# A change to a kernel

A Trainium2 kernel in Tile. Each change is traced through the code before it is run; then its result is given, and at the end why.

## The inputs

From the reference program:

~~~python
D_MODEL = 1024
BATCH = 1
SEQ = 256
DEPTH = 1
CHUNK = 64
Q_BLOCK = 128
HEAD_DIM = 64
D_MIX = D_MODEL
SB_HEADS = 8
SB_WIDTH = SB_HEADS * HEAD_DIM
RW_WIDTH = D_MIX - SB_WIDTH
RW_HEADS = RW_WIDTH // HEAD_DIM
DECAY_LORA = 64
AAA_LORA = 64
GATE_LORA = 128
RW_PROJ = 3 * RW_WIDTH + DECAY_LORA + AAA_LORA + GATE_LORA
PROJ_WIDTH = 3 * SB_WIDTH + RW_PROJ
D_FF = 2816
FFN_HALF = 0.5
RMS_EPS = 1e-6
LNX_EPS = 64e-5
GRID_W = 64
CTX_LEN = 256
EPS = 1e-6
N_HEADS = 8
HEAD_DIM_2 = D_MODEL // 16
QK_W = N_HEADS * 2 * HEAD_DIM_2
V_W = N_HEADS * 2 * HEAD_DIM_2
ATTN_SCALE = HEAD_DIM_2 ** -0.5
ROT_FREQS = HEAD_DIM_2 // 4
ROPE_BASE = 10000.0
LAMBDA_STD = 0.1
F_GROUPS = 4
F_GROUP_DIM = D_MODEL // 8
F_W = F_GROUPS * F_GROUP_DIM
Q_OFF = 0
K_OFF = Q_OFF + QK_W
V_OFF = K_OFF + QK_W
F_OFF = V_OFF + V_W
GA_OFF = F_OFF + F_W
GF_OFF = GA_OFF + D_MODEL
PROJ_W = GF_OFF + D_MODEL
N_GROUPS = 4
EXPERTS_PER_GROUP = 4
N_EXPERTS = N_GROUPS * EXPERTS_PER_GROUP
def setup_inputs(seed=0):
    out = dict(first_inputs(seed))
    for name, value in second_inputs(seed + 1).items():
        if name != "x":
            out[name + "_2"] = value
    return out
def setup_inputs(seed=0):
    import zlib
    import numpy as np
    out = dict(_drawn_inputs(seed))
    spreads = {}
    factors = {'sb_q_norm': 3.624,
     'sb_k_norm': 3.914,
     'rw_w2': 5.597,
     'rw_a0': 3.681,
     'rw_k_k': 4.615,
     'rw_k_a': 3.308,
     'rw_ln_w': 3.91,
     'rw_ln_b': 8.0,
     'norm_ffn2': 3.319,
     'b_mod_2': 3.524,
     'norm1_g_2': 8.0,
     'norm2_g_2': 6.545,
     'lam_q1_2': 64.0,
     'lam_k1_2': 64.0,
     'lam_q2_2': 5.192,
     'lam_k2_2': 4.702,
     'subln_g_2': 8.0,
     'b_router_group_2': 8.0,
     'b_router_expert_2': 8.0,
     'final_g_2': 8.106}
    for name, (base, spread) in spreads.items():
        noise = np.random.default_rng([zlib.crc32(name.encode()), seed]).standard_normal(out[name].shape)
        drawn = base * np.exp(spread * noise) if base else spread * noise
        out[name] = __import__('jax').numpy.asarray(drawn.astype(out[name].dtype))
    for name, factor in factors.items():
        out[name] = (out[name] * factor).astype(out[name].dtype)
    return out
~~~

## The kernel

This version passes the check below. Parts that the changes do not touch are left out, as marked.

~~~python
import itertools
import math
from contextlib import ExitStack
import numpy as np
import concourse.bass as bass
import concourse.tile as tile
from concourse import mybir
F32 = mybir.dt.float32
F32R = mybir.dt.float32r
I32 = mybir.dt.int32
AF = mybir.ActivationFunctionType
OP = mybir.AluOpType
AX = mybir.AxisListType
PSUM = bass.MemoryType.PSUM
T, D, FF = 256, 1024, 2816
EPS = 1e-6
KAP = math.exp(-0.5)
BIG = 1024.0
LAM_INIT = 0.8 - 0.6 * math.exp(0.0)
VEC = {}
_n = 0
for _k, _w in (("n1", 8), ("nm", 8), ("n2", 8), ("g1n", 8), ("g2n", 8), ("sbq", 1), ("sbk", 1),
# ... lines 23 to 26 left out
NV = _n
def constants():
# ... lines 29 to 64 left out
    for cc in (c1, c):
        off, parts, o = {}, [], 0
        for k, v in cc.items():
            v = np.asarray(v, np.float32)
            off[k] = (o, v.shape[1])
            o += v.shape[1]
            parts.append(v)
        out.append((np.ascontiguousarray(np.concatenate(parts, 1)), off))
    return out
(CST1, OFF1), (CST2, OFF2) = constants()
CFG = dict(
    w={"c": 21.4, "z": 6.45, "t": 3.54, "x": 0.93, "u": 0.77, "p": 1.74, "q": 5.56, "e": 7, "a": 3.58,
       "v": 0.58, "o": 2.14, "g": 16.23, "m0": 0.93, "m": 4.02, "ss": 1.8, "prep": 20, "nt": 27.85, "c2": 1.01,
       "od": 1.94, "gp": 8.5, "gb": 1.04, "vx": 0.63, "vu": 0.93, "ot": 2.37, "lo": 0.49, "lm": 1.64,
       "xv": 0.31, "tf": 3.04},
    hp=100, hot={"r": 100, "c": 50, "w": 100, "a": 50},
    nm=17, m1=4,
    order=("sssssssssssssssssssssssssssssssssrrssssPrrrrrrrsrrrrrVrrrrrrrrrrrvvvvvvvvvvvvrvrvrvrvGarvrvvrvarrvrr"
           "rrrrrabbrrrrrrrbmCWrrrrmmaammabbbamaababbabrrmmambbrrarrmmarrbrampmbbpppaambmpppppaabbcwwwwbmwwwwbmw"
           "wwwmmmmccwwwwrrmmcccwwCwWmmcrrccccrrmccrrrrrcmmcmmccrgggrmmrrrmcrrccccrrgrrccrrcmrrrrcmcgwrrcGcrrrcr"
           "ccrcrcgrmccrcccgccccwwccccccccccccwwwwwwwwwwwwwwwwwww"),
    raw=4, hi=3, fp=1, f0=(1, 0), mi=13, ri=5, hn=(9, 11),
    ffn={"4": 16, "2": 11, "1": 2, "m": 12},
    mid={"r4": 9, "r2": 6, "r1": 7, "rm": 16, "v4": 3, "s4": 6, "sm": 6, "gm": 4, "m2": 2, "mm": 2, "pm": 4, "cm": 4, "c1": 2},
    blk={"4": 9, "2": 5, "1": 7, "m": 25}, att={"4": 6, "2": 9},
    moe={"4": 4, "xe": 2, "oh": 2, "h": 3, "1": 2, "m": 16}, raws=(5, 4, 4))
class Stop(Exception):
    pass
def body(tc, I, out, dbg=None, stop=None, R=None):
    nc = tc.nc
    es = ExitStack()
    with es:
        try:
            _body(tc, nc, es, I, out, dbg or {}, stop, dict(CFG, **(R or {})))
        except Stop:
            pass
def _body(tc, nc, es, I, out, dbg, stop, R):
    pool = lambda name, bufs, **k: es.enter_context(tc.tile_pool(name=name, bufs=bufs, **k))
# ... lines 103 to 107 left out
    split = hs.enter_context(tc.tile_pool(name="split", bufs=1, reuse_waits="tile"))
    ph = ExitStack()
    es.enter_context(ph)
    PE, ACT, DVE, POOL = nc.tensor, nc.scalar, nc.vector, nc.gpsimd
    P = {"s": "", "tag": {"a": "s", "b": "s", "p": "r", "g": "r"}, "ps": 0, "n": 0, "n2": 0, "busy": False}
    gens, prio = {}, {}
    def phase(name):
        ph.close()
        P["pool"] = ph.enter_context(tc.tile_pool(name=name, bufs=1, reuse_waits="tile"))
        P["psum"] = ph.enter_context(tc.tile_pool(name="ps" + name, bufs=1, space=PSUM, reuse_waits="tile"))
        P["pairs"] = name == "mid"
        P["b"] = R[name]
        return P["pool"]
    def a4(name, dt=F32):
        return P["att"].tile([128, 1024], dt, name=name, tag="a4", bufs=R["att"]["4"])
    def a2(name, dt=F32):
        return P["att"].tile([128, 512], dt, name=name, tag="a2", bufs=R["att"]["2"])
    def alloc(kind, w, name, dt, tag=None):
        if kind == "2" and P.get("ffn2"):
            return a2(name, dt)
        t = (P["tag"].get(P["s"], P["s"]) if tag is None else tag) + kind
        if t not in P["b"]:
            t = kind
        return P["pool"].tile([128, w], dt, name=name, tag="k" + t, bufs=P["b"][t])
    def t4(name, dt=F32, tag=None):
        return alloc("4", 1024, name, dt, tag)
    def t2(name, dt=F32, tag=None):
        return alloc("2", 512, name, dt, tag)
    def t1(name, dt=F32, tag=None):
        return alloc("1", 256, name, dt, tag)
    def sm(name, w=16):
        assert w <= 32
        return alloc("m", 32, name, F32, None)[:, :w]
    def pa(name):
        t = pp.tile([128, 512], F32, name=name, tag="A", bufs=4)
        return t
    def pc(name, t):
        t = P["psum"].tile([128, 1024], F32, name=name, tag=t, bufs=1)
        return t
    def grab(keep=0):
        while len(P["free"]) <= keep:
            yield True
        return P["free"].pop()
    def pc2(name, t=None):
        if t is None:
            P["n2"] += 1
            t = "CD"[P["n2"] % 2]
        if P["pairs"]:
            t = pc(name, t)
            return [t[:, 0:512], t[:, 512:1024]]
        return [P["psum"].tile([128, 512], F32, name=name, tag=f"{t}{n}", bufs=1) for n in range(2)]
    def start(key, g, off=None):
        gens[key], prio[key] = g, None if off is None else tc.cur_priority + off
    def step(key, n=None):
        s0, p0 = P["s"], tc.cur_priority
        P["s"] = key
        if prio[key] is not None:
            tc.cur_priority = prio[key]
        run(gens[key], n)
        P["s"] = s0
        if prio[key] is not None:
            prio[key] = tc.cur_priority
            tc.cur_priority = p0
    def f32(ap):
        return ap.bitcast(F32)
    def dump(name, ap):
        if name in dbg:
            nc.gpsimd.dma_start(dbg[name], ap)
    def tables(name):
        tc.keep_in_program_order(ACT.preload_act_table_set(name + "_and_others"))
    def mark(name):
        if stop == name:
            raise Stop()
    mm = PE.matmul
    def mm3(o, l, r, first, last):
        mm(o, l[0], r[0], start=first, stop=False)
        mm(o, l[0], r[1], start=False, stop=False)
        mm(o, l[1], r[0], start=False, stop=last)
    nraw = [0]
    def raw_tile():
        return st.tile([128, 2048], F32, name="raw", tag="raw", bufs=R["raw"])
    def load_rows(src, k):
        n, i = R["raws"], nraw[0] % sum(R["raws"])
        if i < n[0]:
            raw = P["raw1"].tile([128, 2048], F32, name="rawa", tag="rawa", bufs=n[0])
        elif i < n[0] + n[1]:
            raw = raw_tile()
        else:
            raw = P["raw2"].tile([128, 2048], F32, name="rawb", tag="rawb", bufs=n[2])
        nraw[0] += 1
        nc.sync.dma_start(raw, src.rearrange("(p k) n -> p (k n)", k=k))
        return raw
    def load(src, nk, n, parts=1):
        raw = raw_tile()
        rv, sv = raw[:, :nk * n].rearrange("p (k n) -> p k n", k=nk), src.rearrange("(k p) n -> p k n", p=128)
        m = nk // parts
        for i in range(parts):
            nc.sync.dma_start(rv[:, m * i:m * i + m], sv[:, m * i:m * i + m])
        return raw
    def split_w(raw, i, sub=None, later=False):
        hi, lo = (split.tile([128, 1024], F32R, name=n, tag=n, bufs=R["hi"]) for n in ("hi", "lo"))
        r = raw[:, 1024 * i:1024 * i + 1024]
        with tc.high_priority(R["hp"] if P["ps"] else 1):
            ACT.activation(hi, r, AF.Copy)
            low = lambda: (sub or DVE).tensor_tensor(lo, r, f32(hi), op=OP.subtract)
            if not later:
                low()
        return hi, lo, low
    def picker(hl_, n):
        per = 1024 // n
        def w(k):
            s_ = slice(n * (k % per), n * (k % per) + n)
            return hl_[k // per][0][:, s_], hl_[k // per][1][:, s_]
        return w
    def chunk(src, nk, n):
        raw = load(src, nk, n)
        return picker([split_w(raw, i) for i in range(nk * n // 1024)], n)
    def cols(w, c0, n, k0=0, nk=8):
        return chunk(w[k0 * 128:(k0 + nk) * 128, c0:c0 + n], nk, n)
    def fm256(w, c0, h, l, nk=8, wk=None, ps=None):
        wk = wk() if wk else cols(w, c0, 256, 0, nk)
        ps = pa("pj") if ps is None else ps
        for f in range(2):
            for k in range(nk):
                wh, wl = wk(k)
                s_ = slice(128 * f, 128 * f + 128)
                mm3(ps[:, 256 * f:256 * f + 256], (wh[:, s_], wl[:, s_]), (h(k), l(k)), k == 0, k == nk - 1)
        return ps
# ... lines 236 to 240 left out
        ps = pa("pj")
# ... lines 242 to 250 left out
    def proj_tm_steps(w, c0, h, l, ps):
        for kh in range(2):
# ... lines 253 to 256 left out
            for k in range(4):
                K = 4 * kh + k
# ... lines 259 to 266 left out
    def wait(name):
        return -max(R["w"][name], 0.01)
    def follow(streams, order):
        late = []
        def advance(k):
            P["s"] = k
            p0, off = tc.cur_priority, R["hot"].get(k, 0)
            tc.cur_priority = p0 - off
            c = next(streams[k], None)
            tc.cur_priority += off
            return c is not True
        def retry():
            for k in dict.fromkeys(late):
                while k in late and advance(k):
                    late.remove(k)
        for k in order:
            if k.isupper():
                if k.lower() not in late:
                    advance(k.lower())
            elif k in late or not advance(k):
                late.append(k)
            elif late:
                retry()
# ... lines 290 to 298 left out
    def proj_tm(w, c0, h, l, ps, pre=None):
        for kh in range(2):
            wk = pre[kh]() if pre else cols(w, c0, 512, 4 * kh, 4)
            for k in range(4):
                K = 4 * kh + k
                wh, wl = wk(k)
                for b in range(2):
                    s = slice(128 * b, 128 * b + 128)
                    mm(ps[b], h(K)[:, s], wh, start=K == 0, stop=False)
                    mm(ps[b], h(K)[:, s], wl, start=False, stop=False)
                    mm(ps[b], l(K)[:, s], wh, start=False, stop=K == 7)
            yield
    def last3(wk, lh, ps, first, last):
        for b in range(len(ps)):
            for n in range(2):
                s_ = slice(512 * n, 512 * n + 512)
                for f in range(2):
                    wh, wl = wk(f)
                    mm3(ps[b][n], lh(f, b), (wh[:, s_], wl[:, s_]), first and f == 0, last and f == 1)
    def down256(w, j, lh, ps, first, last, by_block=False):
# ... lines 319 to 332 left out
    def yield_value(g):
        while True:
            try:
                next(g)
            except StopIteration as e:
                return e.value
    def run(g, n=None):
        k = 0
        while n is None or k < n:
            try:
                next(g)
            except StopIteration:
                return False
            k += 1
        return True
    c1 = cp.tile([128, CST1.shape[1]], F32, name="c1")
    vec = cp.tile([128, NV], F32, name="vec")
    C = lambda k: c1[:, OFF1[k][0]:OFF1[k][0] + OFF1[k][1]]
    V = lambda k, i=0, n=1: vec[:, VEC[k][0] + i:VEC[k][0] + i + n]
    x = []
    nc.sync.dma_start(vec, I["vecs"])
    for b in range(2):
        xb = cp.tile([128, D], F32, name=f"x{b}")
# ... lines 356 to 358 left out
    ones = cp.tile([128, 128], F32, name="ones")
    POOL.memset(ones, 1.0)
    ident = cp.tile([128, 128], F32, name="ident")
    POOL.affine_select(out=ident, in_=ones, pattern=[[1, 128]], compare_op=OP.is_equal, fill=0.0, base=0,
                       channel_multiplier=-1)
    H = [cp.tile([128, 1024], F32R, name=f"H{i}") for i in range(4)]
    K4 = [cp.tile([128, 1024], F32, name=f"K{i}") for i in range(4)]
    nhalf = cp.tile([128, 32], F32, name="nhalf")
    POOL.memset(nhalf, -0.5)
    nones = cp.tile([128, 128], F32, name="nones")
    POOL.memset(nones, -1.0)
    tt = DVE.tensor_tensor
    top, bot = slice(0, 64), slice(64, 128)
    halves = (top, bot)
    def rsqrt(o, ss, scale, eps, n):
        ms = sm("ms", n)
        DVE.tensor_scalar(ms, ss, scale, eps, op0=OP.mult, op1=OP.add)
        POOL.tensor_tensor(o, ms, nhalf[:, :n], op=OP.pow)
    def mean_square(o, xb, scratch):
        ss, ms = sm("ss", 2), sm("ms", 1)
        for n in range(2):
            s_ = slice(512 * n, 512 * n + 512)
            ACT.activation(scratch[:, s_], xb[:, s_], AF.Square, scale=1.0 / 32, accum_out=ss[:, n:n + 1])
        POOL.tensor_scalar(ms, ss[:, 0:1], EPS, ss[:, 1:2], op0=OP.add, op1=OP.add)
        POOL.tensor_tensor(o, ms, nhalf[:, :1], op=OP.pow)
    def normed(xs, name):
        res, rss = [], []
        for b in range(2):
            xn, rs = t4(name), sm("rs", 1)
            mean_square(rs, xs[b], xn)
            res.append(xn)
            rss.append(rs)
        for b in range(2):
            for n in range(2):
                s_ = slice(512 * n, 512 * n + 512)
                DVE.tensor_scalar(res[b][:, s_], xs[b][:, s_], rss[b], None, op0=OP.mult)
        return res
    def hl(name, tag=None):
        if tag == "H":
            h, l = H[0:2], H[2:4]
        else:
            h = [t4(name + "h", F32R, tag) for _ in range(2)]
            l = [t4(name + "l", F32R, tag) for _ in range(2)]
        v = lambda ts: (lambda k: ts[k // 4][:, 256 * (k % 4):256 * (k % 4) + 256])
        return v(h), v(l)
    def tslot(pss, k):
        return pss[(0, 2, 1, 3)[k % 4]][:, 256 * (k // 4):256 * (k // 4) + 256]
# ... lines 406 to 422 left out
    def split2(dh, dl, src):
        ACT.activation(dh, src, AF.Copy)
        tt(dl, src, f32(dh), op=OP.subtract)
# ... lines 426 to 429 left out
        part = lambda t, n: t[:, 512 * n:512 * n + 512]
        def square(b, n):
            ACT.activation(part(xn[b], n), part(xs[b], n), AF.Square, scale=1.0 / 32, accum_out=ss[b][:, n:n + 1])
        def rstd(b):
            ms = sm("ms", 1)
            POOL.tensor_scalar(ms, ss[b][:, 0:1], EPS, ss[b][:, 1:2], op0=OP.add, op1=OP.add)
            POOL.tensor_tensor(rs[b], ms, nhalf[:, :1], op=OP.pow)
        def scaled(b, n):
            DVE.tensor_scalar(part(xn[b], n), part(xs[b], n), rs[b], None, op0=OP.mult)
        def transposed(b):
            for k in range(8):
                PE.transpose(tslot(pss, k)[:, 128 * b:128 * b + 128], xn[b][:, 128 * k:128 * k + 128], ident)
        with tc.manual_schedule(engines={mybir.EngineType.Activation, mybir.EngineType.DVE, mybir.EngineType.Pool}):
# ... lines 443 to 464 left out
            def low(k):
                if bias is None:
                    DVE.scalar_tensor_tensor(l(k), tslot(pss, k), sc(k), f32(h(k)), op0=OP.mult, op1=OP.subtract)
                else:
                    tt(l(k), ts[k], f32(h(k)), op=OP.subtract)
# ... lines 470 to 486 left out
    def swiglu(xs, g, wg, wu, wd, pre=None):
# ... lines 488 to 495 left out
        acc = [pc2("acc") for _ in range(2)]
        nch = FF // 256
        pend = None
        def down(j, hT, order=False):
            s_ = lambda f, b: slice(256 * f + 128 * b, 256 * f + 128 * b + 128)
            down256(wd, j, lambda f, b: (hT[0][:, s_(f, b)], hT[1][:, s_(f, b)]), acc, j == 0, j == nch - 1, order)
# ... lines 502 to 517 left out
        def add(b, n):
            o = xs[b][:, 512 * n:512 * n + 512]
            DVE.scalar_tensor_tensor(o, acc[b][n], 0.5, o, op0=OP.mult, op1=OP.add)
        M["evac"] = add
        yield
    SC = cp.tile([128, 8, 32], F32, name="SC")
    def silu_c():
        POOL.memset(SC, 0.0)
        for r, nm in ((0, "c"), (1, "cc")):
            ACT.activation(SC[:, :, r], V(nm, 0, 8), AF.Silu)
    modF = cp.tile([128, 3, 4, 4, 2], F32, name="modF")
    sh2p, sc2p, n2p = (cp.tile([128, 8], F32, name=n) for n in ("sh2p", "sc2p", "n2p"))
# ... lines 530 to 534 left out
        tt(t, t, mrow[c], op=OP.add)
# ... lines 536 to 547 left out
    def mod_bcast(hl_, j):
        pg, q = pa("gbp"), slice(32 * j, 32 * j + 1)
        for n in range(2):
            mm(pg, onesr[q], hl_[n][q], start=n == 0, stop=n == 1, tile_position=(32 * j, 0))
        return pg
    w2i = I["w_in_2"]
    col = lambda t: (lambda k: t[:, k:k + 1])
    def modv(name, v, r, norm=None):
        t = cp.tile([128, 8], F32, name=name)
        src = modF[:, v // 2, :, 2 * (v % 2):2 * (v % 2) + 2, r].rearrange("p b j -> p j b")
        tv = t.rearrange("p (j b) -> p j b", j=2)
        if norm is None:
            DVE.tensor_copy(tv, src)
        else:
            DVE.tensor_scalar(tv, src, 1.0, None, op0=OP.add)
            tt(t, t, V(norm, 0, 8), op=OP.mult)
        mods[name] = t
    mod_src = lambda c, k: I["w_mod_2"][128 * k:128 * k + 128, 2048 * c:2048 * c + 2048]
    loaded, todo = {}, [(c, k) for c in range(3) for k in range(8)]
    def mod_load():
        c, k = todo.pop(0)
        loaded[c, k] = [(a4 if "att" in P else t4)("wm") for _ in range(2)]
        for n in range(2):
            nc.sync.dma_start(loaded[c, k][n], mod_src(c, k)[:, 1024 * n:1024 * n + 1024])
    def modulation():
        mrs = [cp.tile([128, 512], F32, name=f"modr{i}") for i in range(2)]
        for c in range(3):
            mr = mrs[c % 2]
            for kh in range(2):
                ps = pa("modp")
                for k in range(4 * kh, 4 * kh + 4):
                    wm = loaded.pop((c, k), None)
                    if wm is None:
                        todo.remove((c, k))
                        raw = st.tile([128, 2048], F32, name="raw", tag="raw", bufs=R["raw"])
# ... lines 583 to 640 left out
    def context_values(n):
        h, l = hl("", "H")
        ps = [pa("vcp") for _ in range(2)]
        yield from proj_tm_steps(w2i, 2048 + 512 * n, h, l, ps)
        for b in range(2):
            ACT.activation(K4[2 + b][:, 512 * n:512 * n + 512], ps[b], AF.Copy)
# ... lines 647 to 651 left out
    for i, _ in enumerate(swiglu(x, gain("n1"), I["ffn1_gate"], I["ffn1_up"], I["ffn1_down"], pre)):
        if i > 1 and i % 2 and len(loaded) < R["m1"]:
            mod_load()
    FIRST = (0, 256)
# ... lines 656 to 667 left out
    omu = cp.tile([128, 14], F32, name="omu")
    DVE.tensor_scalar(omu, V("mu", 0, 14), -1.0, 1.0, op0=OP.mult, op1=OP.add)
    def shift_mix(ps, xo, mu0):
        uom = [(ps[:, 256 * j:256 * j + 256], xo[:, 256 * j:256 * j + 256], mu0 + j) for j in range(2)]
        for u, o, m in uom:
            ACT.activation(o, u, AF.Copy, scale=omu[:, m:m + 1])
        for u, o, m in uom:
            DVE.scalar_tensor_tensor(o[:, 1:], u[:, 0:255], V("mu", m), o[:, 1:], op0=OP.mult, op1=OP.add)
    def done():
        M["h"] = M.get("h", 0) + 1
    def win256(c):
        return psq[c] if c in psq else (yield from fm256_steps(win, c, M["hT"], M["lT"]))
    def proj4(c0, mu0, name, xo=None):
        xo = xo or t4(name)
        for i in range(2):
            ps = yield from win256(c0 + 256 * i)
            shift_mix(ps, xo[:, 512 * i:512 * i + 512], mu0 + 2 * i)
        M[name] = xo
        done()
    def rwkv():
        hT, lT = M["hT"], M["lT"]
# ... lines 689 to 692 left out
        ps = yield from win256(3072)
# ... lines 694 to 731 left out
        DVE.tensor_tensor_scan(cs, E1, sw, 0.0, op0=OP.mult, op1=OP.add)
        tt(sw, cs, sw, op=OP.subtract)
# ... lines 734 to 739 left out
        tt(kk, kk, sq, op=OP.mult)
# ... lines 741 to 746 left out
        tt(kf, kf, xK, op=OP.mult)
        tt(av, kk, av, op=OP.mult)
# ... lines 749 to 759 left out
        LM = [[t4("LM") for _ in range(2)] for _ in range(2)]
# ... lines 761 to 781 left out
        A, TD = t1("A"), t1("TD")
# ... lines 783 to 789 left out
        Q = t2("Q")
# ... lines 791 to 798 left out
        X = t2("X")
# ... lines 800 to 806 left out
        def mm32(ps, l, r):
            for n in range(16):
                for g in range(4):
                    p_ = slice(32 * g, 32 * g + 32)
                    mm(ps[p_, 32 * n:32 * n + 32], l[p_, 32 * n:32 * n + 32], r[p_, 32 * n:32 * n + 32],
                       start=True, stop=True, tile_position=(32 * g, 32 * g))
        ps = pa("zp")
# ... lines 814 to 817 left out
        ps = pa("tp")
# ... lines 819 to 821 left out
        tt(T2, Tm, ps, op=OP.add)
        Tm = T2
        TT = t2("TT")
        DVE.transpose(TT, Tm)
        yield wait("t")
        TF = t4("TF")
        tf = TF.rearrange("p (n t) -> p n t", t=64)
        POOL.memset(TF, 0.0)
        Z = t2("Z")
# ... lines 831 to 854 left out
        XV = []
        for c in range(4):
# ... lines 857 to 863 left out
            X = t1("XV")
# ... lines 865 to 870 left out
        for c in range(4):
            X = XV[c]
# ... lines 873 to 892 left out
            if c < 3:
# ... lines 894 to 900 left out
                if c:
                    SP = t1("SP")
# ... lines 903 to 918 left out
            if c < 3:
                S = Sn
# ... lines 921 to 930 left out
    def side():
# ... lines 932 to 955 left out
        for i in range(2):
            B = t4("BKt")
# ... lines 958 to 1031 left out
        hT, lT = M["hT"], M["lT"]
# ... lines 1033 to 1072 left out
        def causal(t):
            for u in range(2):
                v = t[:, 384 * u:384 * u + 384].rearrange("p (n t) -> p n t", t=128)[:, 0:3:2, :]
                POOL.affine_select(out=v, in_=v, pattern=[[0, 2], [1, 128]], compare_op=OP.is_gt, fill=0.0, base=0,
                                   channel_multiplier=-1)
# ... lines 1078 to 1129 left out
    def rows_tm(w, h, l, ps, js=range(4)):
        for j in js:
            down256(w, j, lambda f, b: (h(2 * j + f)[:, 128 * b:128 * b + 128], l(2 * j + f)[:, 128 * b:128 * b + 128]),
                    ps, j == 0, j == 3, j == 3)
# ... lines 1134 to 1149 left out
        acc = M["acc"] = [None, None]
# ... lines 1151 to 1184 left out
    def mod_steps():
        yield wait("m0")
        for _ in range(R["nm"]):
            if next(gens["m"], True):
                break
            yield 0.95
            yield wait("m")
    with tc.manual_schedule(engines={mybir.EngineType.PE}):
# ... lines 1193 to 1196 left out
    acc = M["acc"]
# ... lines 1198 to 1206 left out
    P["att"] = att.enter_context(tc.tile_pool(name="att", bufs=1, side="right", reuse_waits="tile"))
    P["ffn2"] = True
    for i, _ in enumerate(swiglu(x, lambda k: V("n2", k), I["ffn2_gate"], I["ffn2_up"], I["ffn2_down"])):
# ... lines 1210 to 1226 left out
    DVE.tensor_reduce(l2, lpp, axis=AX.X, op=OP.add)
# ... lines 1228 to 1230 left out
    DVE.tensor_scalar(nl, nl, LAM_INIT, None, op0=OP.subtract)
    ps = pa("nlp")
    mm(ps[:, 0:1], ones[0:1, :], nl, start=True, stop=True)
    nlam = cp.tile([128, 1], F32, name="nlam")
# ... lines 1235 to 1239 left out
    def rope(ps, b, o, scale):
        cosb = C2("cos")[:, 64 * b:64 * b + 64][:, None, :].to_broadcast([128, 8, 64])
        sv = C2("sin")[:, 64 * b:64 * b + 64].rearrange("p (a r f) -> p a r f", a=2, r=2)
        pv = ps.rearrange("p (h a r f) -> p h a r f", h=8, a=2, r=2)
        t = a2("ropet")
        tv = t.rearrange("p (h a r f) -> p h a r f", h=8, a=2, r=2)
        for r in range(2):
            tt(tv[:, :, :, r, :], pv[:, :, :, 1 - r, :], sv[:, :, r, :][:, None].to_broadcast([128, 8, 2, 16]), op=OP.mult)
        tt(o.rearrange("p (h d) -> p h d", h=8), ps.rearrange("p (h d) -> p h d", h=8), cosb, op=OP.mult)
        tt(o, o, t, op=OP.add)
# ... lines 1250 to 1252 left out
        def tr(ro):
            q = a4("qk2T")
            for jj in range(2):
                pt = pa("qkt")
                for j in range(2):
                    for b in range(2):
                        PE.transpose(pt[:, 256 * j + 128 * b:256 * j + 128 * b + 128],
                                     ro[b][:, 256 * jj + 128 * j:256 * jj + 128 * j + 128], ident)
                ACT.activation(q[:, 512 * jj:512 * jj + 512], pt, AF.Copy, scale=scale)
            dst.append(q)
# ... lines 1263 to 1275 left out
    def v_proj():
        Vl.extend([a4("Vl") for _ in range(2)])
        for n in range(2):
            ps = pc2("vlp")
            yield from proj_tm(w2i, 2048 + 512 * n, hT, lT, ps)
            for b in range(2):
                ACT.activation(Vl[b][:, 512 * n:512 * n + 512], ps[b], AF.Copy)
# ... lines 1283 to 1295 left out
    def side_bank():
        side_n[0] += 1
        return P["psum"].tile([128, 512], F32, name="pj", tag=f"D{side_n[0] % 2}", bufs=1)
# ... lines 1299 to 1337 left out
        def norm(n):
            for b in range(2):
                rs = sm("rs8", 4)
                rsqrt(rs, ss8[b][:, 4 * n:4 * n + 4], 1.0 / 128, EPS, 4)
                hv = heads[b][:, 512 * n:512 * n + 512].rearrange("p (h d) -> p h d", h=4)
                tt(hv, hv, rs[:, :, None].to_broadcast([128, 4, 128]), op=OP.mult)
        def turn(n):
            ps = [side_bank() for _ in range(2)]
            for b in range(2):
                for k in range(4):
                    o = 256 * (k // 2) + 128 * b
                    PE.transpose(ps[k % 2][:, o:o + 128], heads[b][:, 512 * n + 128 * k:512 * n + 128 * k + 128], ident)
            h_, l_ = t4("aTh", F32R), t4("aTl", F32R)
            for k in range(4):
                src, o = ps[k % 2][:, 256 * (k // 2):256 * (k // 2) + 256], slice(256 * k, 256 * k + 256)
                ACT.activation(h_[:, o], src, AF.Copy, scale=sub)
                DVE.scalar_tensor_tensor(l_[:, o], src, sub, f32(h_[:, o]), op0=OP.mult, op1=OP.subtract)
            aT_.append((h_, l_))
# ... lines 1356 to 1378 left out
    def fourier():
# ... lines 1380 to 1383 left out
        AB = [t4("AB") for _ in range(2)]
        for b in range(2):
            for gg in range(2):
                ps = pa("fft")
                for g in range(2):
                    G = 2 * gg + g
# ... lines 1390 to 1393 left out
        for gg in range(2):
            ps = pa("fft2")
            for g in range(2):
                G = 2 * gg + g
# ... lines 1398 to 1416 left out
    def gate_a(i):
        ACT.activation(sga[i // 2][:, 512 * (i % 2):512 * (i % 2) + 512],
                       fm256(w2i, 3584 + 256 * i, hT, lT, ps=side_bank()), AF.Tanh, scale=0.5)
    sc2, sh2 = mods["sc2"], mods["sh2"]
    wr, rbias = cp.tile([128, 8, 20], F32, name="wr"), cp.tile([128, 20], F32, name="rbias")
    ltr = cp.tile([128, 256], F32R, name="ltr")
    def router():
        nc.sync.dma_start(wr[:, :, 0:4], I["w_router_group_2"].rearrange("(k p) n -> p k n", p=128))
        nc.sync.dma_start(wr[:, :, 4:20], I["w_router_expert_2"].rearrange("(k p) n -> p k n", p=128))
        nc.sync.dma_start(rbias, rows("rb"))
        nc.sync.dma_start(n2p.rearrange("p (h j) -> p h j", h=2),
                          bass.AP(tensor=I["n2row"].tensor, offset=I["n2row"].offset, ap=[[4, 128], [512, 2], [1, 4]]))
        DVE.tensor_copy(ltr[:, 0:128], C("lt"))
# ... lines 1430 to 1432 left out
        tt(shw, wr, b8(sh2), op=OP.mult)
        DVE.tensor_reduce(shs, shw.rearrange("p k n -> p n k"), axis=AX.X, op=OP.add)
        tt(wr, wr, b8(sc2), op=OP.mult)
        ps = pa("rbp")
# ... lines 1437 to 1451 left out
    P["raw1"] = es.enter_context(tc.tile_pool(name="raw1", bufs=1, side="right", reuse_waits="tile"))
    g1b, g2b = K4[1], K4[3]
    part = lambda t, n: t[:, 512 * n:512 * n + 512]
    for n in range(2):
        ACT.activation(part(g1b, n), mod_bcast(mhl[0], n), AF.Copy)
        ACT.activation(part(g2b, n), mod_bcast(mhl[1], 2 + n), AF.Copy)
    aTh, aTl = (lambda k, n=n: aT_[k // 4][n][:, 256 * (k % 4):256 * (k % 4) + 256] for n in range(2))
    yh, yl = hl("y2", "H")
    for i in range(4):
        pA = fm256(I["w_attn_out_2"], 256 * i, aTh, aTl)
# ... lines 1462 to 1465 left out
        for f in range(2):
            k, yf = 2 * i + f, ya[:, 256 * f:256 * f + 256]
            ACT.activation(yh(k), yf, AF.Copy, scale=0.5)
            DVE.scalar_tensor_tensor(yl(k), yf, 0.5, f32(yh(k)), op0=OP.mult, op1=OP.subtract)
    acc = [pc2("acc") for _ in range(2)]
    rows_tm(I["w_out_2"], yh, yl, acc)
    L, rsx = cp.tile([128, 2, 20], F32, name="L"), cp.tile([128, 2], F32, name="rsx")
    xnh, xnl, xT = H[0:2], H[2:4], [t4("xT") for _ in range(2)]
    pl = pa("lgp")
    route = tc.manual_schedule(engines={mybir.EngineType.DVE, mybir.EngineType.Activation})
    route.__enter__()
    def x_add(b):
        ss, ms = sm("ss", 2), sm("ms", 1)
        for n in range(2):
            t, o = t2("mixt"), part(x[b], n)
            tt(t, acc[b][n], part(g1b, n), op=OP.mult)
            tt(o, o, t, op=OP.add)
            ACT.activation(t, o, AF.Square, scale=1.0 / 32, accum_out=ss[:, n:n + 1])
        POOL.tensor_scalar(ms, ss[:, 0:1], EPS, ss[:, 1:2], op0=OP.add, op1=OP.add)
        POOL.tensor_tensor(rsx[:, b:b + 1], ms, nhalf[:, :1], op=OP.pow)
        dump(f"x4_{b}", x[b])
    def x_turn(b):
        for kh in range(2):
            ps = pa("trp")
            for k in range(4):
                o = 512 * kh + 128 * k
                PE.transpose(ps[:, 128 * k:128 * k + 128], x[b][:, o:o + 128], ident)
            if b:
                DVE.tensor_copy(part(xT[b], kh), ps)
            else:
                ACT.activation(part(xT[b], kh), ps, AF.Copy)
    rows4 = lambda t: t.rearrange("p (h q j) -> p h j q", h=2, j=4)
    tiles4 = lambda t: t.rearrange("p (h j q) -> p h j q", h=2, j=4)
    def x_high(b):
        for h in range(2):
            ACT.activation(tiles4(xnh[b])[:, h], rows4(x[b])[:, h], AF.Copy, scale=rsx[:, b:b + 1])
    def x_low(b):
        for h in range(2):
            DVE.scalar_tensor_tensor(tiles4(xnl[b])[:, h], rows4(x[b])[:, h], rsx[:, b:b + 1], tiles4(f32(xnh[b]))[:, h],
                                     op0=OP.mult, op1=OP.subtract)
    def logits(b):
        for k in range(8):
            mm(pl[:, 32 * b:32 * b + 20], xT[b][:, 128 * k:128 * k + 128], wr[:, k, :], start=k == 0, stop=k == 7)
    rk, sel = cp.tile([128, 2, 5, 4], F32, name="rk"), cp.tile([128, 2, 4], F32, name="sel")
    m16 = cp.tile([128, 2, 16], F32R, name="m16")
# ... lines 1511 to 1517 left out
        tt(gt, vj, vi, op=OP.is_gt)
        tt(eq, vj, vi, op=OP.is_equal)
        tt(eq, eq, tri, op=OP.mult)
        tt(gt, gt, eq, op=OP.add)
# ... lines 1522 to 1538 left out
    P["raw2"] = hs.enter_context(tc.tile_pool(name="raw2", bufs=1, reuse_waits="tile"))
    mp = phase("moe")
    def s3(name, n=4):
        return sm(name, 2 * n).rearrange("p (b n) -> p b n", b=2)
# ... lines 1543 to 1545 left out
    big = lambda name, dt=F32: mp.tile([128, 2, 16], dt, name=name, tag=name, bufs=1)
# ... lines 1547 to 1549 left out
    mm(pr[:, 16:32], ltr[:, 0:128], m16[:, 1, :], start=False, stop=True)
    oh = [alloc("oh", 1024, "oh", F32R, "") for _ in range(2)]
    def one_hot(b, e0, n):
        tt(oh[b].rearrange("p (e s) -> p e s", e=16)[:, e0:e0 + n],
           C("iota")[:, None, 0:64].to_broadcast([128, n, 64]),
           pr[:, 16 * b + e0:16 * b + e0 + n, None].to_broadcast([128, n, 64]), op=OP.is_equal)
# ... lines 1556 to 1560 left out
    def fold(v, name, op, r=None):
        a, r = sm(name + "a", 4), sm(name + "f", 2) if r is None else r
        av = a.rearrange("p (b n) -> p b n", b=2)
        pt_(av, v[:, :, 0:2], v[:, :, 2:4], op=op)
        pt_(r[:, :, None], av[:, :, 0:1], av[:, :, 1:2], op=op)
        return r
    def chosen(v, name):
        a, r = big(name + "a"), s3(name)
        a = by4(a)
        pt_(a, v, g4(sel), op=OP.mult)
        pt_(a[:, :, 0:2], a[:, :, 0:2], a[:, :, 2:4], op=OP.add)
        pt_(r, a[:, :, 0], a[:, :, 1], op=OP.add)
        return r
    gl = L[:, :, 0:4]
    leg, rke = chosen(by4(L[:, :, 4:20]), "leg"), chosen(rk[:, :, 1:5], "rke")
    e1_, e2_ = s3("e1"), s3("e2")
    for i, e in enumerate((e1_, e2_)):
        POOL.tensor_scalar(e, rke, float(i), None, op0=OP.is_equal)
    ed, tg, td = sm("ed", 10), s3("tg"), s3("td")
# ... lines 1580 to 1597 left out
    ghl = mp.tile([128, 2, 2, 4], F32R, name="ghl", tag="ghl", bufs=1)
    POOL.tensor_copy(ghl[:, :, 0], gates)
    pt_(ghl[:, :, 1], gates, f32(ghl[:, :, 0]), op=OP.subtract)
    gov, ov, ovs = big("gov"), big("ov"), sm("ovs", 2)
    POOL.tensor_scalar(ov, pr16, 64.0 - BIG, None, op0=OP.is_ge)
    pt_(ov, ov, f32(m16), op=OP.mult)
    pt_(by4(gov), by4(ov), e4(gates), op=OP.mult)
    fg = K4[2]
    nc.gpsimd.dma_start(fg, bass.AP(tensor=I["final_g_2"].tensor, offset=I["final_g_2"].offset, ap=[[0, 128], [1, D]]))
    gsl = sm("gsl", 8)
    novi = mp.tile([1, 1], I32, name="novi", tag="novi", bufs=1)
    xe, hps, yaccs, hTs, backs = {}, {}, {}, {}, {}
    experts = (I["w_exp_gate_2"], I["w_exp_up_2"], I["w_exp_down_2"])
    def gather(p):
        t = alloc("xe", 2048, "xe", F32, "")
        for u in range(2):
            xe[p + u] = lambda k, u=u: t[:, 256 * k + 128 * u:256 * k + 128 * u + 128]
        for k in range(8):
            if k % 2 == 0:
                ps = pa("gat")
            o, s_ = ps[:, 256 * (k % 2):256 * (k % 2) + 256], slice(128 * k, 128 * k + 128)
            for i, w in enumerate((xnh, xnl)):
                for b in range(2):
                    mm(o, w[b][:, s_], oh[b][:, 128 * p:128 * p + 256], start=i + b == 0, stop=i + b == 2)
            DVE.tensor_scalar(t[:, 256 * k:256 * k + 256], o, sc2p[:, k:k + 1], sh2p[:, k:k + 1], op0=OP.mult, op1=OP.add)
            if p == 0 and k in (1, 3):
                one_hot(k // 2, 4, 12)
    def places():
        ps = pa("gsl")
        for p in range(8):
            o = ps[:, 4 * p:4 * p + 4].rearrange("p (h i) -> p h i", h=2)
            for b in range(2):
                mm(o, oh[b][:, 128 * p:128 * p + 128], ghl[:, b, :, 2 * (p % 2):2 * (p % 2) + 2], start=b == 0, stop=b == 1)
        v = ps[:, 0:32].rearrange("p (q h i) -> p q h i", h=2, i=2)
        for u, s_ in enumerate(halves):
            DVE.tensor_copy(gsl[s_], v[s_, :, 0, u])
            tt(gsl[s_], gsl[s_], v[s_, :, 1, u], op=OP.add)
        DVE.tensor_reduce(ovs, ov, axis=AX.X, op=OP.add)
# ... lines 1636 to 1639 left out
    def back(p):
        t = backs[p] = t1("back", F32R)
        ps = pa("oht")
        for b in range(2):
            PE.transpose(ps[:, 128 * b:128 * b + 128], f32(oh[b][:, 128 * p:128 * p + 128]), ident)
        DVE.tensor_copy(t, ps[:, 0:256])
    def pair_mm(o, l, r, first, last):
        for u in range(2):
            mm(o[halves[u]], l[:, 64 * u:64 * u + 64], r[u], start=first, stop=last, tile_position=(0, 64 * u))
    def product(p, w, ps):
        for h in range(2):
            raw = [load_rows(w[2 * p + u][512 * h:512 * h + 512], 4) for u in range(2)]
            for j in range(4):
                k = 4 * h + j
                pair_mm(ps, xe[p](k), [r[:, 512 * j:512 * j + 512] for r in raw], k == 0, k == 7)
    def gate(p):
        ps = pa("pg")
        product(p, experts[0], ps)
        hps[p] = alloc("h", 512, "hp", F32, "")
        ACT.activation(hps[p], ps, AF.Silu)
    def up(p):
        ps = pa("pu")
        product(p, experts[1], ps)
        DVE.scalar_tensor_tensor(hps[p], ps, gsl[:, p:p + 1], hps[p], op0=OP.mult, op1=OP.mult)
    def hidden_T(hp, t):
        ps = pa("eT")
        for f in range(4):
            o = 256 * (f // 2) + f % 2
            PE.transpose(ps[:, 128 * f:128 * f + 128], hp[:, o:256 * (f // 2) + 256:2], ident)
        ACT.activation(t, ps, AF.Copy)
        return t
    def down(p):
        yaccs[p] = pc2("yacc")
        raws = []
        for j in range(2):
            raws.append([load_rows(experts[2][2 * p + u][256 * j:256 * j + 256], 2) for u in range(2)])
        steps = [(f, n) for f in range(4) for n in range(2)]
        if p == 7:
            steps.sort(key=lambda v: v[1])
        for f, n in steps:
            o = 1024 * (f % 2) + 512 * n
            pair_mm(yaccs[p][n], hTs[p][:, 128 * f:128 * f + 128], [r[:, o:o + 512] for r in raws[f // 2]], f == 0, f == 3)
    def scatter(p):
        yf, yh_, yl_ = t4("yf"), t4("yh", F32R), t4("yl", F32R)
        for n in range(2):
            tt(part(yf, n), yaccs[p][n], part(g2b, n), op=OP.mult)
            ACT.activation(part(yh_, n), part(yf, n), AF.Copy)
            tt(part(yl_, n), part(yf, n), f32(part(yh_, n)), op=OP.subtract)
        def add():
            for n in range(2):
                for b in range(2):
                    r, ps = backs[p][:, 128 * b:128 * b + 128], pa("scat")
                    mm(ps, r, part(yh_, n), start=True, stop=False)
                    mm(ps, r, part(yl_, n), start=False, stop=True)
                    tt(part(x[b], n), part(x[b], n), ps, op=OP.add)
        return add
    def overflow():
        nov = nc.values_load(novi, min_val=0, max_val=512)
        with tc.If(nov > 0):
            xo = []
            for b in range(2):
                t, xT = t4("yf"), t4("yh")
                tt(t, f32(xnh[b]), f32(xnl[b]), op=OP.add)
                for k in range(8):
                    ps = pa("gat")
                    PE.transpose(ps[:, 0:128], t[:, 128 * k:128 * k + 128], ident)
                    DVE.tensor_scalar(xT[:, 128 * k:128 * k + 128], ps[:, 0:128], sc2p[:, k:k + 1], sh2p[:, k:k + 1],
                                      op0=OP.mult, op1=OP.add)
                xo.append(xT)
            acc = [pc2("yacc") for _ in range(2)]
            for e in range(16):
                hp, hT = t4("hp"), t4("hT")
                hp, hT = ([part(t, b) for b in range(2)] for t in (hp, hT))
                for w in range(2):
                    ps = [pa("pg") for _ in range(2)]
                    for h in range(2):
                        raw = load_rows(experts[w][e][512 * h:512 * h + 512], 4)
                        for j in range(4):
                            k = 4 * h + j
                            for b in range(2):
                                mm(ps[b], xo[b][:, 128 * k:128 * k + 128], raw[:, 512 * j:512 * j + 512], start=k == 0,
                                   stop=k == 7)
                    for b in range(2):
                        if w:
                            DVE.scalar_tensor_tensor(hp[b], ps[b], gov[:, b, e:e + 1], hp[b], op0=OP.mult, op1=OP.mult)
                        else:
                            ACT.activation(hp[b], ps[b], AF.Silu)
                for b in range(2):
                    hidden_T(hp[b], hT[b])
                for j in range(2):
                    raw = load_rows(experts[2][e][256 * j:256 * j + 256], 2)
                    for i in range(2):
                        f = 2 * j + i
                        for b in range(2):
                            for n in range(2):
                                o = 1024 * i + 512 * n
                                mm(acc[b][n], hT[b][:, 128 * f:128 * f + 128], raw[:, o:o + 512], start=e == 0 and f == 0,
                                   stop=e == 15 and f == 3)
            for b in range(2):
                t = t4("yf")
                for n in range(2):
                    tt(part(t, n), acc[b][n], part(g2b, n), op=OP.mult)
                    tt(part(x[b], n), part(x[b], n), part(t, n), op=OP.add)
    gather(0)
    route.__exit__(None, None, None)
    with tc.manual_schedule(engines={mybir.EngineType.PE}):
        add = None
        for p in range(8):
            gate(p)
            if p:
                down(p - 1)
                add = scatter(p - 1)
            else:
                places()
            up(p)
            if p % 2 and p < 7:
                gather(p + 1)
            back(p)
            if add:
                add()
            hTs[p] = hidden_T(hps[p], alloc("h", 512, "hT", F32, ""))
            if p == 6:
                overflow()
        down(7)
        scatter(7)()
    xn, sq = [t4("xn") for _ in range(2)], t4("sq")
    rs, ss = [sm("rs", 1) for _ in range(2)], [sm("ss", 2) for _ in range(2)]
    for n in range(2):
        for b in range(2):
            ACT.activation(part(sq, n), part(x[b], n), AF.Square, scale=1.0 / 32, accum_out=ss[b][:, n:n + 1])
            if not (b and n):
                tt(part(xn[b], n), part(x[b], n), part(fg, n), op=OP.mult)
    for b in range(2):
        ms = sm("ms", 1)
        POOL.tensor_scalar(ms, ss[b][:, 0:1], EPS, ss[b][:, 1:2], op0=OP.add, op1=OP.add)
        POOL.tensor_tensor(rs[b], ms, nhalf[:, :1], op=OP.pow)
    for b in range(2):
        for n in range(2):
            o = part(xn[b], n)
            if b and n:
                DVE.scalar_tensor_tensor(o, part(x[b], n), rs[b], part(fg, n), op0=OP.mult, op1=OP.mult)
            elif n:
                DVE.tensor_scalar(o, o, rs[b], None, op0=OP.mult)
            else:
                ACT.activation(o, o, AF.Copy, scale=rs[b])
            (nc.sync if n else nc.scalar).dma_start(out[0, 128 * b:128 * b + 128, 512 * n:512 * n + 512], o)
def arrays_of(inputs):
    a = {k: np.ascontiguousarray(np.asarray(v)) for k, v in inputs.items()}
# ... lines 1788 to 1809 left out
def kernel(**inputs):
# ... lines 1811 to 1815 left out
    for name, a in arrays_of(inputs).items():
        arrays[f"in_{name}_dram"] = a
        args[name] = nc.dram_tensor(f"in_{name}_dram", a.shape, mybir.dt.from_np(a.dtype), kind="ExternalInput").ap()
    out = nc.dram_tensor("out_0_dram", (1, T, D), F32, kind="ExternalOutput").ap()
    with _tile.TileContext(nc) as tc:
        body(tc, args, out)
    r = _run(nc, [arrays], core_ids=[0])
    return r.results[0]["out_0_dram"]
~~~

## The check

Each version is built for the chip and then run in the instruction-level simulator with its race detector on. The run must end, and the outputs must be finite and agree with the reference within bounds. A version can fail by a data race, a semaphore race, a deadlock, NaN or inf, wrong values, a read of memory that it has not written, or a refusal by the build. The simulator fills memory that was never written with NaN and refuses most reads of bytes that still belong to an earlier tile. Tile gives a tile its slot at its first write; tiles of one tag take their slots in the order in which the code first writes them, while other ready work may be reordered; a deadlock over slots is found when the kernel is built. The race detector takes semaphore waits and drains, with what follows from them, as order. Queue order serves between TensorE's matmuls and transposes, except in the row-tile case below; on another engine it does not order a compute instruction's write after an earlier compute instruction's read, whatever the distance. It also counts as data races, when nothing orders them, two engines on one PSUM bank and 32-partition quadrant, reads included; two matmuls from different row tiles of one tiling mode into one bank and quadrant; and two Pool instructions in which different Q7 cores both read or both write the same 16 partitions, the cores being counted from each operand's start partition. A wait on an engine's compute instruction covers its earlier compute instructions. Most reads of SBUF or PSUM bytes last written under another tensor's name are refused, padding included.

## Change 1, to the kernel above

~~~diff
--- before.py
+++ after.py
@@ -87,7 +87,7 @@
     ffn={"4": 16, "2": 11, "1": 2, "m": 12},
     mid={"r4": 9, "r2": 6, "r1": 7, "rm": 16, "v4": 3, "s4": 6, "sm": 6, "gm": 4, "m2": 2, "mm": 2, "pm": 4, "cm": 4, "c1": 2},
     blk={"4": 9, "2": 5, "1": 7, "m": 25}, att={"4": 6, "2": 9},
-    moe={"4": 4, "xe": 2, "oh": 2, "h": 3, "1": 2, "m": 16}, raws=(5, 4, 4))
+    moe={"4": 4, "xe": 2, "oh": 2, "h": 4, "1": 2, "m": 16}, raws=(5, 4, 3))
 class Stop(Exception):
     pass
 def body(tc, I, out, dbg=None, stop=None, R=None):
@@ -1646,20 +1646,24 @@
     def pair_mm(o, l, r, first, last):
         for u in range(2):
             mm(o[halves[u]], l[:, 64 * u:64 * u + 64], r[u], start=first, stop=last, tile_position=(0, 64 * u))
-    def product(p, w, ps):
-        for h in range(2):
-            raw = [load_rows(w[2 * p + u][512 * h:512 * h + 512], 4) for u in range(2)]
+    ahead = {}
+    def fetch(p, i):
+        n = 512 if i < 2 else 256
+        return [[load_rows(experts[i][2 * p + u][n * h:n * h + n], n // 128) for u in range(2)] for h in range(2)]
+    def product(p, i, ps):
+        raws = ahead.pop((p, i), None) or fetch(p, i)
+        for h, raw in enumerate(raws):
             for j in range(4):
                 k = 4 * h + j
                 pair_mm(ps, xe[p](k), [r[:, 512 * j:512 * j + 512] for r in raw], k == 0, k == 7)
     def gate(p):
         ps = pa("pg")
-        product(p, experts[0], ps)
+        product(p, 0, ps)
         hps[p] = alloc("h", 512, "hp", F32, "")
         ACT.activation(hps[p], ps, AF.Silu)
     def up(p):
         ps = pa("pu")
-        product(p, experts[1], ps)
+        product(p, 1, ps)
         DVE.scalar_tensor_tensor(hps[p], ps, gsl[:, p:p + 1], hps[p], op0=OP.mult, op1=OP.mult)
     def hidden_T(hp, t):
         ps = pa("eT")
@@ -1670,9 +1674,7 @@
         return t
     def down(p):
         yaccs[p] = pc2("yacc")
-        raws = []
-        for j in range(2):
-            raws.append([load_rows(experts[2][2 * p + u][256 * j:256 * j + 256], 2) for u in range(2)])
+        raws = ahead.pop((p, 2), None) or fetch(p, 2)
         steps = [(f, n) for f in range(4) for n in range(2)]
         if p == 7:
             steps.sort(key=lambda v: v[1])
@@ -1694,52 +1696,44 @@
                     tt(part(x[b], n), part(x[b], n), ps, op=OP.add)
         return add
     def overflow():
+        def some(w, k, i, n):
+            t = t4("few")
+            nc.sync.dma_start(t.rearrange("p (k n) -> p k n", k=n), w.rearrange("(p k) n -> p k n", k=k)[:, i:i + n])
+            return t
         nov = nc.values_load(novi, min_val=0, max_val=512)
         with tc.If(nov > 0):
-            xo = []
-            for b in range(2):
-                t, xT = t4("yf"), t4("yh")
-                tt(t, f32(xnh[b]), f32(xnl[b]), op=OP.add)
-                for k in range(8):
-                    ps = pa("gat")
-                    PE.transpose(ps[:, 0:128], t[:, 128 * k:128 * k + 128], ident)
-                    DVE.tensor_scalar(xT[:, 128 * k:128 * k + 128], ps[:, 0:128], sc2p[:, k:k + 1], sh2p[:, k:k + 1],
-                                      op0=OP.mult, op1=OP.add)
-                xo.append(xT)
-            acc = [pc2("yacc") for _ in range(2)]
-            for e in range(16):
-                hp, hT = t4("hp"), t4("hT")
-                hp, hT = ([part(t, b) for b in range(2)] for t in (hp, hT))
-                for w in range(2):
-                    ps = [pa("pg") for _ in range(2)]
-                    for h in range(2):
-                        raw = load_rows(experts[w][e][512 * h:512 * h + 512], 4)
-                        for j in range(4):
-                            k = 4 * h + j
-                            for b in range(2):
-                                mm(ps[b], xo[b][:, 128 * k:128 * k + 128], raw[:, 512 * j:512 * j + 512], start=k == 0,
-                                   stop=k == 7)
-                    for b in range(2):
-                        if w:
-                            DVE.scalar_tensor_tensor(hp[b], ps[b], gov[:, b, e:e + 1], hp[b], op0=OP.mult, op1=OP.mult)
-                        else:
-                            ACT.activation(hp[b], ps[b], AF.Silu)
+            e_ = mybir.EngineType
+            with tc.manual_schedule(engines={e_.PE, e_.DVE, e_.Activation, e_.Pool, e_.SP}):
                 for b in range(2):
-                    hidden_T(hp[b], hT[b])
-                for j in range(2):
-                    raw = load_rows(experts[2][e][256 * j:256 * j + 256], 2)
-                    for i in range(2):
-                        f = 2 * j + i
-                        for b in range(2):
+                    t, xT = t4("yf"), t4("yh")
+                    tt(t, f32(xnh[b]), f32(xnl[b]), op=OP.add)
+                    for k in range(8):
+                        ps = pa("gat")
+                        PE.transpose(ps[:, 0:128], t[:, 128 * k:128 * k + 128], ident)
+                        DVE.tensor_scalar(xT[:, 128 * k:128 * k + 128], ps[:, 0:128], sc2p[:, k:k + 1], sh2p[:, k:k + 1],
+                                          op0=OP.mult, op1=OP.add)
+                    acc = pc2("yacc")
+                    for e in range(16):
+                        hp = alloc("h", 512, "hp", F32, "")
+                        for i in range(2):
+                            ps = pa("pg")
+                            for k in range(8):
+                                if k % 2 == 0:
+                                    raw = some(experts[i][e][512 * (k // 4):512 * (k // 4) + 512], 4, k % 4, 2)
+                                mm(ps, xT[:, 128 * k:128 * k + 128], part(raw, k % 2), start=k == 0, stop=k == 7)
+                            if i:
+                                DVE.scalar_tensor_tensor(hp, ps, gov[:, b, e:e + 1], hp, op0=OP.mult, op1=OP.mult)
+                            else:
+                                ACT.activation(hp, ps, AF.Silu)
+                        hT = hidden_T(hp, alloc("h", 512, "hT", F32, ""))
+                        for f in range(4):
+                            raw = some(experts[2][e][256 * (f // 2):256 * (f // 2) + 256], 2, f % 2, 1)
                             for n in range(2):
-                                o = 1024 * i + 512 * n
-                                mm(acc[b][n], hT[b][:, 128 * f:128 * f + 128], raw[:, o:o + 512], start=e == 0 and f == 0,
-                                   stop=e == 15 and f == 3)
-            for b in range(2):
-                t = t4("yf")
-                for n in range(2):
-                    tt(part(t, n), acc[b][n], part(g2b, n), op=OP.mult)
-                    tt(part(x[b], n), part(x[b], n), part(t, n), op=OP.add)
+                                mm(acc[n], hT[:, 128 * f:128 * f + 128], part(raw, n), start=e + f == 0, stop=e == 15 and f == 3)
+                    t = t4("yf")
+                    for n in range(2):
+                        tt(part(t, n), acc[n], part(g2b, n), op=OP.mult)
+                        tt(part(x[b], n), part(x[b], n), part(t, n), op=OP.add)
     gather(0)
     route.__exit__(None, None, None)
     with tc.manual_schedule(engines={mybir.EngineType.PE}):
@@ -1759,6 +1753,7 @@
                 add()
             hTs[p] = hidden_T(hps[p], alloc("h", 512, "hT", F32, ""))
             if p == 6:
+                ahead.update({k: fetch(*k) for k in ((7, 0), (6, 2), (7, 1))})
                 overflow()
         down(7)
         scatter(7)()
~~~

### Trace

1. The diff, hunk by hunk.
 - CFG: the "h" tag of pool moe goes from 3 to 4 slots; `raws` goes from (5, 4, 4) to (5, 4, 3), so "rawb" has 3 slots and the cycle is 12 loads.
 - `ahead`, `fetch`, `product`, `gate`, `up`: loading moves into `fetch(p, i)`, all four tiles at once; weights are named by index; a stored fetch is popped if present.
 - `down`: takes `ahead.pop((p, 2), None) or fetch(p, 2)`.
 - `overflow`: new `some` loads [128, 1024] tiles on tag "4". The body is now per row block b, under a manual schedule for five engines. hp and hT move to tag "h", and there is one `pc2("yacc")` per b.
 - Main loop: at p == 6, `fetch` for (7,0), (6,2), (7,1) comes before `overflow()`.

2. Shapes in `fetch`. For i = 0 or 1, n = 512 and n // 128 = 4, so the call is `load_rows(experts[i][2p+u][512h:512h+512], 4)`: 128 partitions of 4 × 512 = 2048 floats. For i = 2, n = 256 and k = 2, giving 2 × 1024 = 2048. Both fill the [128, 2048] tile. The result is indexed [h][u]; `product` enumerates h and reads `r[:, 512 * j:...]` with k = 4h + j, and `down` reads `raws[f // 2]`. These are the old indices, so no operand changes.

3. Are the right stored tiles popped? At p = 7 the code calls gate(7), key (7,0); down(6), key (6,2); up(7), key (7,1). All three exist, are non-empty lists, and each is popped once. Then `down(7)` asks for (7,2), which is absent, and fetches it. Trips 0 to 6 find nothing stored and fetch as they go. No tile is consumed twice.

4. Can twelve loads ahead starve for slots? `nraw[0] % 12` gives 5 rawa, 4 raw and 3 rawb per cycle, and the tag "raw" has `bufs=R["raw"]` = 4, which agrees. In trip p = 6 the loads are gate(6), down(5), up(6): 12 tiles, each slot once. The next 12 reuse exactly those slots, whatever the phase of the counter. Each waits for matmuls of gate(6), down(5) or up(6), all earlier than the If in PE's manual order. None of those matmuls waits on the new loads. After them, down(7)'s four tiles reuse the four oldest slots of the cycle, the tiles of gate(7), whose matmuls precede down(7). No cycle arises. The new `overflow` calls no `load_rows`, so the If takes no slot from these tags while the twelve are held.

5. Does loading all four tiles before the first matmul in `product` matter on ordinary trips? Four tiles take at most four of 12 slots, and after the first two trips the earlier holders are earlier products on PE. Closed.

6. Tag "4" inside the If, four slots. Before it, scatter(5)'s yf, yh, yl are read by the splits and by `add()`, all coded before `overflow()`. Inside, at b = 0: t takes one slot, xT a second. t is released after its eight transposes. xT is held through e = 15, i = 1, k = 7. First few tile: e = 0, i = 0, k = 0; the next at k = 2 takes another slot; the rest pass through the slots other than xT's.
 Would a strict rotation return to xT's slot? The allocator takes from a free pool; the passing version also held two xo tiles for all 16 experts while hp and hT cycled on the two other slots. So one long holder and three cycling slots suffice.
 At the tail, `t4("yf")` is written by VectorE after the last matmuls of acc, when xT is already dead. At b = 1, t and xT find free slots again. scatter(6) follows in code order.

7. Does the five-engine program order deadlock? Execution in written order is itself feasible. SP's load of a few tile waits only for earlier instructions, mostly matmuls; PE's matmul waits for that load; VectorE's evacuation of "gat" precedes the next pair of uses of the four "A" banks; ScalarE's Silu precedes the VectorE product, and the transposes and the eT copy follow. At most t, xT and two few tiles are held at once early on. Every wait points backwards, so no loop closes.

8. Tag "h". At the If, hTs[6] is live for down(6); hps[6] died at its transposes, hps[5] and hTs[5] earlier. The If cycles hp and hT, at most two at once and perhaps one from the neighbouring expert: within 4. hps[7] is first written after the If in the code. Space: one more 512-float slot adds 2048 bytes per partition, one rawb less removes 8192, so the sum falls.

9. PSUM. `pairs` is false in phase moe, so `pc2` gives two one-bank tiles, C0/C1 or D0/D1. Two calls were made before and two now, so parity afterwards is unchanged. Live in the If: acc in two banks and up to four A banks. Starts: `start=e + f == 0` is true once for each acc[n], each in its own bank, and "pg" and "eT" lie in other banks. The Trainium skill says of PSUM that a first matmul's flag clears the written bits over its own whole bank and quadrants; here no other open group shares acc's bank. Full 128-row matmuls, no row tiles. scatter(5) reads yaccs[5] before the If.

10. Indices in `some`. k = 0 loads rows 4p + 0 and 4p + 1; k = 1 reads `part(raw, 1)`, row 1. k = 2 loads `2:4`, and k = 3 reads row 3. k = 4 to 7 repeats with the second 512 rows. This equals the old j = k % 4. For down, f = 3: rows 256:512, i = 1, n = 1, a [128, 1, 1024] view, then halves by n: the old `1024*i + 512*n`. Each few tile is wholly written by its DMA before a matmul reads it; xT is written over all 1024 columns by k = 0 to 7. Is there an expert term lost by the b split? acc is restarted for each b, sums 16 × 4 steps, and is added to x[b] scaled by g2b: same value.

11. Operands: the new DMA is a plain SP copy HBM to SBUF without cast, as hardware descriptors require. VectorE's product has one PSUM input, hp in SBUF and a gov scalar; all start at partition 0. The matmuls are F32 with F32.

12. Order across the If. The 12 prefetches may be in flight when it is entered, a new situation. The readers are PE matmuls after the If, and Tile puts the waits at each reader for a producer outside the block. No instruction in the If touches those tiles, in either branch. The Trainium skill on DMA warns that in-flight DMAs sharing a semaphore can fill each other's count; Tile assigns and counts these waits, as it did for earlier overlapping loads. How nested `manual_schedule` treats SP is not printed; the verdict does not rest on it.

13. Weighing. No slot cycle, wrong index, unwritten read or bank overlap was found. The riskiest new access is xT holding one of four "4" slots while few tiles cycle by DMA; it is closed by the free-slot choice and by `mm(ps, xT[...], part(raw, k % 2), ...)`, which releases the few tiles of gate and up in order. What remains is builder behaviour around outstanding loads and nested schedules. The forecast is a pass.

Verdict before the run: it passes the check (chance of passing: 83 in 100).

### Result

The version deadlocked.

~~~text
DeadlockException: Deadlock detected!
Tile hp_10032 (needed by I-10000, BassTileConditionalBlock from kernel.py::1704) is waiting for a slot of tag 'kh' of pool 'moe' (bufs=4); only 1 of that tag's slots is held (by hT_9955), but this control-flow block can't start until as many are free as its body uses.
Tile raw_12086 (needed by I-12087, InstDMACopy from kernel.py::198) is waiting for a slot of tag 'raw' (without tag= or offset=, a tile's tag is its name) of pool 'stage' (bufs=4); all of that tag's slots are held by raw_9962, raw_9980, raw_9982, raw_9984.
Tile rawb_12088 (needed by I-12089, InstDMACopy from kernel.py::198) is waiting for a slot of tag 'rawb' (without tag= or offset=, a tile's tag is its name) of pool 'raw2' (bufs=3); all of that tag's slots are held by rawb_9964, rawb_9966, rawb_9968.
If the tiles on a line above must be live at the same time, raise bufs= for their tag or give some of them another tag.
  line 1815, in kernel: with _tile.TileContext(nc) as tc:
~~~

## Trying a fix

The first line names hp_10032, written in the If, tag "kh" of pool moe: one of four slots is held, by hT_9955, yet the block needs more than the three free ones. hT_9955 is hTs[6], filled before `overflow()` and read by down(6) after it. The change moved the If's hp and hT to that tag: 2 x 16 x 2 = 64 tiles, so the body evidently counts all four slots, though step 8 counted only live tiles. The raw_12086 and rawb_12088 lines are down(7)'s loads; their holders are prefetches whose readers follow the stuck block, so they are consequences. The If must use a tag with nothing live across it. Tag "4" qualifies and needs no space; more "h" slots would likely raise the demand too.

~~~diff
--- before.py
+++ after.py
@@ -1715,5 +1715,5 @@
                     acc = pc2("yacc")
                     for e in range(16):
-                        hp = alloc("h", 512, "hp", F32, "")
+                        hp = part(t4("hp"), 0)
                         for i in range(2):
                             ps = pa("pg")
@@ -1726,5 +1726,5 @@
                             else:
                                 ACT.activation(hp, ps, AF.Silu)
-                        hT = hidden_T(hp, alloc("h", 512, "hT", F32, ""))
+                        hT = hidden_T(hp, part(t4("hT"), 0))
                         for f in range(4):
                             raw = some(experts[2][e][256 * (f // 2):256 * (f // 2) + 256], 2, f % 2, 1)
~~~

The If no longer touches "kh", and scatter(5) frees tag "4" before it. Inside, xT, one of hp and hT, and two few tiles fill four slots at the tightest point; hp goes after its transposes and few tiles after their matmuls, so written order advances. No space is added. The remaining risks are a slot order inside the block that is stricter than this count, and faults around the nested schedule or the twelve outstanding loads that the deadlock hid. Chance of passing: 77 in 100.

The patched version passed the check.

The run confirms that moving the If's hp and hT to tag "4" removes the deadlock, and that the change's other parts pass with it; the patched version was not run on a chip. The patch cures the fault for the check and gives up only the If's use of tag "h". The printed code does not show whether the run took the If, since the lines that set `novi` are left out. "The If must use a tag with nothing live across it" is too strong as a rule: the message asks only that as many slots be free as the body uses, so a tile may stay live in the tag if the body leaves it a slot. Moving the If's tiles is also likely not the only way out: `down(6)` with `scatter(6)` and its `add()` before the If would remove the holder (not run).

## Why change 1 failed

The rule comes from the message: a control-flow block "can't start until as many are free as its body uses". The slots must be free at entry, so a tile filled before the block and read after it in PE's written order closes a cycle once the body counts every slot of its tag. Before the change the body drew hp and hT with `t4` and no "h" tile, so a hidden tile held across the If did not matter.

On a chip. The build stops while the instructions are being ordered, so no program exists and nothing reaches a chip.

The trace in hindsight. Step 8 had the place and misjudged it: "The If cycles hp and hT, at most two at once and perhaps one from the neighbouring expert: within 4." It assumed that the block needs only as many slots as are live at once, as straight code does. The block is scheduled as one unit. `hTs[p] = ...` before `overflow()`, and `down(p - 1)` in the next trip, showed the holder before the run.

Step 7's "Every wait points backwards, so no loop closes" is therefore false. Step 4's "No cycle arises" holds for the load tags alone. Step 6 made for tag "4" the check that step 8 did not carry through: it saw that scatter(5)'s tiles are last read before the block, and the patched version, which passed, relies on that. Step 13 ranked xT as the riskiest access and missed the shared tag.

To carry over. When a conditional block draws tiles from a tag, list the tiles of that tag that are written before the block and last read after it. The block needs all the slots that the tiles drawn in its body use to be free at entry, not only as many as are live at one moment.
